# A change to a kernel

A Trainium2 kernel in raw Bass. Each change is traced through the code before it is run; then its result is given, and at the end why.

## The inputs

From the reference program:

~~~python
D_MODEL = 1024
BATCH = 1
SEQ = 256
DEPTH = 2
CHUNK = 64
N_A = DEPTH // 2
N_B = DEPTH - N_A
N_DENSE = (DEPTH + 1) // 2
N_MOE = DEPTH // 2
GMLP_CHUNK = 128
A_FFN = 6 * D_MODEL
A_HALF = A_FFN // 2
A_GROUPS = 8
A_GROUP_DIM = A_HALF // A_GROUPS
B_HEAD_DIM = 64
B_HEADS = D_MODEL // B_HEAD_DIM
Q_BLOCK = 128
D_FF = ((8 * D_MODEL // 3 + 255) // 256) * 256
N_EXPERTS = 8
TOP_K = 2
D_EXPERT = 7 * D_MODEL // 2
RMS_EPS = 1e-6
NEG_INF = -1e30
DEPTH_2 = 1
MIX_WIDTH = D_MODEL
ATT_HEADS = 8
ATT_HEAD_DIM = 64
ATT_W = ATT_HEADS * ATT_HEAD_DIM
ROPE_DIM = ATT_HEAD_DIM // 4
ROPE_THETA = 500000.0
MOBA_BLOCK = 256
MOBA_TOPK = 3
Q_BLOCK_2 = 64
MLSTM_HEADS = 4
MLSTM_QK_DIM = 64
MLSTM_V_DIM = 128
ML_QK_W = MLSTM_HEADS * MLSTM_QK_DIM
ML_V_W = MLSTM_HEADS * MLSTM_V_DIM
MLSTM_CHUNK = 64
D_FF_2 = 4 * D_MODEL
EPS = 1e-6
IN_SPLITS = (ATT_W, ATT_W, ATT_W, ML_QK_W, ML_QK_W, ML_V_W, ML_V_W, MLSTM_HEADS, MLSTM_HEADS)
_drawn_inputs = setup_inputs
def setup_inputs(seed=0):
    out = dict(first_inputs(seed))
    for name, value in second_inputs(seed + 1).items():
        if name != "x":
            out[name + "_2"] = value
    return out
def setup_inputs(seed=0):
    import zlib
    import numpy as np
    out = dict(_drawn_inputs(seed))
    spreads = {}
    factors = {'kv_norm_g': 8.0,
     'kv_b_f': 2.775,
     'k_norm_g': 2.831,
     'b_norm_g': 3.402,
     'q_norm_g': 8.0,
     'b_igate_2': 64.0,
     'g_mlstm_out_2': 66.917,
     'g_mix_post_2': 54.525,
     'g_mlp_pre_2': 55.826,
     'g_mlp_post_2': 84.64,
     'm_norm_g': 4.067}
    for name, (base, spread) in spreads.items():
        noise = np.random.default_rng([zlib.crc32(name.encode()), seed]).standard_normal(out[name].shape)
        drawn = base * np.exp(spread * noise) if base else spread * noise
        out[name] = __import__('jax').numpy.asarray(drawn.astype(out[name].dtype))
    for name, factor in factors.items():
        out[name] = (out[name] * factor).astype(out[name].dtype)
    return out
~~~

## The kernel

This version passes the check below. Parts that the changes do not touch are left out, as marked.

~~~python
from contextlib import ExitStack
import math
import numpy as np
import concourse.bass as bass
from concourse import mybir
ALU = mybir.AluOpType
ACT = mybir.ActivationFunctionType
F32 = mybir.dt.float32
I32 = mybir.dt.int32
U32 = mybir.dt.uint32
F32R = mybir.dt.float32r
AX_X = mybir.AxisListType.X
P = 128
S = 256
NT = S // P
# ... lines 16 to 32 left out
HD = 64
AUG = HD + 2
KA, QA = 0, HEADS * AUG
VA, GA = 2 * HEADS * AUG, 2 * HEADS * AUG + D
# ... lines 37 to 41 left out
ATT_H = 8
ML_H = 4
# ... lines 44 to 65 left out
TURN_OF = {what: g for g, what in enumerate(TURNS)}
RAW, HIGH = 8, 4
DENSE_FIRST, MOE_AFTER = {}, 97
QKVG = ("K", "Q", "V", "K", "Q", "V", "G", "G")
# ... lines 70 to 76 left out
    at = 16 * s + 4 * q + kk
# ... lines 78 to 89 left out
UNITS2 = 2 * ATT_H + 2 * ML_H
# ... lines 91 to 109 left out
DENSE_UNITS = (("av", 16), ("au", 16), ("ao", 12), ("fu", 22), ("fo", 11), ("qk", 16), ("bo", 4),
               ("pr", 12), ("po", 4), ("mu", 16), ("md", 16))
# ... lines 112 to 117 left out
assert DENSE_FIRST["pr"] == MOE_AFTER
# ... lines 119 to 132 left out
        self.eng, self.sem, self.n, self.offset = eng, sem, 0, 0
# ... lines 134 to 137 left out
def build(nc, t, out):
    with ExitStack() as ctx:
        def sb(name, shape, dt=F32):
            return ctx.enter_context(nc.sbuf_tensor(name, shape, dt))
        def sem(name):
            return ctx.enter_context(nc.semaphore(name))
        arena_at = -(-nc.sbuf_base // 32) * 32
        ctx.enter_context(nc.sbuf_tensor("arena", [P, SLOTS * SLAB + NT * ROW + 32 * S + KD * S + 8], F32))
# ... lines 146 to 155 left out
        xT_lo_all = place(KD * S, 12 * UNIT, "xT_lo_all", F32R)
        xT_sum_all = place(KD * S, 13 * UNIT, "xT_sum_all", F32)
# ... lines 158 to 160 left out
        hT_all = place(32 * S, hT_at, "hT_all", F32)
        hT_hi_all = place(32 * S, hT_at, "hT_hi_all", F32R)
        xT_all = place(KD * S, hT_at + 32 * S, "xT_all", F32)
        xT_hi_all = place(KD * S, hT_at + 32 * S, "xT_hi_all", F32R)
        e_high = place(5 * UNIT, hT_at, "e_high", F32R)
        assert 5 * UNIT == 32 * S + KD * S
# ... lines 167 to 169 left out
        causal = sb("causal", [P, S])
# ... lines 171 to 187 left out
        saved_rows = nc.dram_tensor("saved_rows", (S, D), F32, kind="Internal").ap()
# ... lines 189 to 193 left out
        hT = hT_all[:, :].rearrange("p (k s) -> p k s", s=S)
# ... lines 195 to 197 left out
        xT = xT_all[:, :].rearrange("p (k s) -> p k s", s=S)
        xT_hi = xT_hi_all[:, :].rearrange("p (k s) -> p k s", s=S)
        xT_lo = xT_lo_all[:, :].rearrange("p (k s) -> p k s", s=S)
        hT_hi = hT_hi_all[:, :].rearrange("p (k s) -> p k s", s=S)
        hT_lo = work_r[:, 0:32 * S].rearrange("p (k s) -> p k s", s=S)
        xT_sum = xT_sum_all[:, :].rearrange("p (k s) -> p k s", s=S)
        turned_p = xT_sum_all[:, 0:4 * S].rearrange("p (b s) -> p b s", b=4)
        aT_lo = work_r[:, :].rearrange("p (c n) -> p c n", c=NT)
        mixed_lo = hT_hi[:, KD:2 * KD, :]
        def p_of(u, nk):
            return xn_all[:, D + (u % 4) * S:D + (u % 4) * S + nk]
        ws_raw = hT_all[:, 24 * S:24 * S + GROUPS * P].rearrange("p (g j) -> p g j", g=GROUPS)
        x_scaled = hT_all[:, 0:KD * S].rearrange("p (k s) -> p k s", s=S)
        gain_rows = hT_all[0:74, 23 * S:23 * S + P]
        wsT = hT_all[:, 28 * S:28 * S + GROUPS * P]
        post_gain1 = work[:, 0, PROJ:PROJ + D]
        post_gain2 = ring[:, 6 * SLAB + KD * S:6 * SLAB + KD * S + D]
# ... lines 215 to 288 left out
        def columns_phase(name):
            ph = Phase(name)
            ph.full, ph.done, ph.half_used = sem(f"{name}_full"), sem(f"{name}_done"), sem(f"{name}_half_used")
# ... lines 292 to 296 left out
        av, au, fu, qk, pr, mu = (columns_phase(n) for n in ("av", "au", "fu", "qk", "pr", "mu"))
        ao, fo, bo, po, md = (rows_phase(n, 4 * d) for d, n in enumerate(("ao", "fo", "bo", "po", "md")))
        phases = (av, au, ao, fu, fo, qk, bo, pr, po, mu, md)
# ... lines 300 to 307 left out
        def consumed(eng, n):
# ... lines 309 to 315 left out
            elif u % 2:
                eng.wait_ge(ph.full, 2 * (u // 2 + 1))
# ... lines 318 to 372 left out
                                                             op0=ALU.mult, op1=ALU.subtract)
            if pieces is None or 3 in pieces:
                ins.then_inc(dense_lo, 1)
        def unit_ahead2(s, part):
            return pr.first + 2 * (s + 1) + part if s < pr.slabs - 1 else po.first + 2 * (s + 1 - pr.slabs) + part
        def scores2(u):
            m = u - 2 * ATT_H
            hd, q = (u // 2, u % 2) if m < 0 else (m % ML_H, m // ML_H)
            return hd, q, P * (q + 1)
        def weights2(u, nk):
            return xn_all[:, (u % 4) * S:(u % 4) * S + nk]
        def unit_ahead(s, part):
            return qk.first + 2 * (s + 1) + part if s < qk.slabs - 1 else bo.first + part
        def make_both(make, eng, ph, s):
            for part in range(2):
                make(eng, ph.first + 2 * s + part)
        def make_slab(make, eng, ph, s, after):
            if s < ph.slabs:
                make_both(make, eng, ph, s)
            else:
                make_both(make, eng, after, 0)
        class Attention:
            def __init__(self, name):
                self.full = sem(f"{name}_logits_full")
                self.max_ready = sem(f"{name}_max_ready")
                self.p_ready = sem(f"{name}_p_ready")
                self.out_full = sem(f"{name}_out_full")
                self.out_done = sem(f"{name}_out_done")
        att1, att2 = Attention("att1"), Attention("mix")
        head_squared = sem("head_squared")
        head_summed = sem("head_summed")
        sums_copied = sem("sums_copied")
        ones_ready = sem("ones_ready")
        heads_ready = sem("heads_ready")
        att_gated = sem("att_gated")
        weights_ready = sem("mlstm_weights_ready")
# ... lines 409 to 414 stand in the diff
        up_part_used = sem("up_part_used")
        up_full = sem("up_full")
        up_read = sem("up_read")
        e_silu_ready = sem("e_silu_ready")
        down_used = sem("down_used")
        y_full = sem("y_full")
        y_hi_ready = sem("y_hi_ready")
        y_lo_ready = sem("y_lo_ready")
        gather_full = sem("gather_full")
        gathered = [sem("gathered_s"), sem("gathered_v")]
        scatter_full = sem("scatter_full")
        scatter_added = sem("scatter_added")
        pick_ready = sem("pick_ready")
        token_ready = sem("token_ready")
        rows_saved = sem("rows_saved")
        rows_asked = sem("rows_asked")
        rows_landed = sem("rows_landed")
        index_full = sem("index_full")
        index_ready = sem("index_ready")
        e_turned = sem("e_turned")
        e_turned_hi = sem("e_turned_hi")
        e_turned_lo = sem("e_turned_lo")
        y_hi = work_r[:, 0:D]
        routeT = work_r[:, 1024:1280]
        pick = work_all[:, 1280:1536].rearrange("p (c s) -> p c s", c=NT)
        y_lo = work_r[:, 1536:2560]
        e_silu = work_all[:, 2560:3072]
        e_hid = work_all[:, 3072:4096].rearrange("p (b n) -> p b n", b=2)
        e_hT_hi = work_r[:, 4096:5120].rearrange("p (b n) -> p b n", b=2)
        e_hT_lo = work_r[:, 5120:6144].rearrange("p (b n) -> p b n", b=2)
        xg_hi = work_r[:, 6144:6144 + KD * P]
        xg_lo = work_r[:, 7168:7168 + KD * P]
        COLS = 2 * E + 1
        best = routing[:, 0:16].rearrange("p (c e) -> p c e", c=NT)
        row_gains = xn[:, 1, :]
        unused = work_all[:, 6144:6144 + D]
# ... lines 451 to 528 left out
        def second_head_copy(copy, mul, g, bank):
            if g < 12:
                dst = hT[0:HD, 2 * g:2 * g + 2, :]
                src = bank[0:HD, :].rearrange("p (h s) -> p h s", h=2)
                if g < 4 or g >= 10:
                    return mul(dst, src, HD ** -0.5)
                return copy(dst, src)
            return copy(hT[0:2, 2 * g:2 * g + 2, :], bank[0:2, :].rearrange("p (h s) -> p h s", h=2))
        block = ctx.enter_context(nc.Block())
        @block.sync
        def _(sp):
            f_in_pairs = t["f_w_in"][0].rearrange("(k p) (b n) -> p k b n", p=P, b=2)
            columns = {"av": (a_in, A_HALF), "au": (a_in, 0), "pr": (w_in2, 0), "mu": (w_up2, 0)}
            by_rows = {"ao": a_out, "fo": f_out, "bo": b_out, "po": w_out2, "md": w_down2}
            def qk_columns(s):
                what = QKVG[s]
                at = (D if what in "VG" else 0) + BANK * QKVG[:s].count(what)
                return kv_w if what in "KV" else b_in, at - s * BANK
# ... lines 547 to 624 left out
        def _(pool):
# ... lines 626 to 633 left out
            nc.gpsimd.affine_select(out=causal[:, :], in_=causal[:, :], compare_op=ALU.is_ge, fill=MASKED, base=P,
                                    pattern=[[-1, S]], channel_multiplier=1).then_inc(consts_ready, 1)
# ... lines 636 to 645 left out
                              ("mlp2", t["g_mlp_pre_2"][0])):
                pool.dma_start(row(name, KD), src.rearrange("(k p) -> k p", p=P)).then_inc(gain_rows_landed, 16)
            pool.dma_start(gain_rows[GC["mix"] + 4:GC["mix"] + 8, :],
                          t["g_mlstm_out_2"][0].rearrange("(k p) -> k p", p=P)).then_inc(gain_rows_landed, 16)
            pool.dma_start(row("bs", GROUPS), t["a_b_spatial"][0]).then_inc(gain_rows_landed, 16)
            pool.dma_start(gain_rows[GC["kq"]:GC["kq"] + 1, 0:HD], t["k_norm_g"].rearrange("(a n) -> a n", a=1)
                          ).then_inc(gain_rows_landed, 16)
            pool.dma_start(gain_rows[GC["kq"] + 1:GC["kq"] + 2, 0:HD], t["q_norm_g"]).then_inc(gain_rows_landed, 16)
            pool.dma_start(ws_raw, t["a_w_spatial"][0].rearrange("g i j -> i g j")).then_inc(spatial_landed, 16)
            pool.dma_start(w_forget[:, :, :], kv_w[:, :, 2 * D:2 * D + HEADS]).then_inc(small_landed, 16)
            pool.dma_start(w_router[:, :, :], t["m_w_router"][0].rearrange("(k p) n -> p k n", p=P)
                          ).then_inc(small_landed, 16)
            pool.dma_start(w_if[:, :, :], w_in2[:, :, PROJ:PROJ + 2 * ML_H]).then_inc(small_landed, 16)
            pool.dma_start(b_forget[:, :], t["kv_b_f"].rearrange("(a n) -> a n", a=1).to_broadcast([P, HEADS])
                          ).then_inc(small_landed, 16)
            pool.dma_start(b_if[:, 0:ML_H], t["b_igate_2"].to_broadcast([P, ML_H])).then_inc(small_landed, 16)
            pool.dma_start(b_if[:, ML_H:2 * ML_H], t["b_fgate_2"].to_broadcast([P, ML_H])).then_inc(small_landed, 16)
            pool.dma_start(pos_i[:, :], t["positions_2"][0].rearrange("(c p) -> p c", p=P),
                          allow_slow_non_contiguous=True).then_inc(small_landed, 16)
            nc.gpsimd.iota(token[:, :], pattern=[[P, NT]], base=0, channel_multiplier=1,
                           allow_small_or_imprecise_dtypes=True).then_inc(token_ready, 1)
            pool.wait_ge(att1.out_full, 2 * HEADS)
            pool.dma_start(row_gains, t["m_norm_g"].to_broadcast([P, D])).then_inc(row_gains_landed, 16)
            pool.wait_ge(bo.used, 2)
            nc.gpsimd.memset(y_hi.bitcast(F32), 0.0)
            nc.gpsimd.memset(y_lo.bitcast(F32), 0.0).then_inc(y_lo_ready, 1)
            nc.gpsimd.memset(routeT.bitcast(F32), 0.0).then_inc(y_lo_ready, 1)
            pool.wait_ge(xn_ready, 4)
            for c in range(NT):
                pool.dma_start(saved_rows[c * P:(c + 1) * P, :], xn[:, c, :]).then_inc(rows_saved, 16)
            pool.wait_ge(rows_saved, 16 * NT)
            pool.wait_ge(rounds_ready, 1)
            rounds = pool.value_load(rounds_i[0:1, 0:1], min_val=1, max_val=2)
            with pool.Fori(0, rounds * E) as it:
                pool.wait_ge(index_ready, it + 1)
                pool.wait_ge(gather_full, it * 2 + 2)
# ... lines 682 to 687 stand in the diff
            roots = [0]
            def take_root(w):
                roots[0] += 1
                act.wait_ge(variance_ready, roots[0])
                nc.scalar.activation(root[:, 0:w], variance[:, 0:w], ACT.Sqrt).then_inc(root_ready, 1)
            act.dma_start(gain_rows[0:KD, :], t["a_norm_g"][0].rearrange("(k p) -> k p", p=P)).then_inc(first_rows_landed, 16)
            def odd_turn(tf, tc, g, copy):
                act.wait_ge(tf, g + 1)
                copy(T[1]).then_inc(tc[1], 1)
            def square(c, ready=None, junk=None):
                if ready is not None:
                    act.wait_ge(h_ready, ready)
                nc.scalar.activation(xn[:, c, :] if junk is None else junk, h[:, c, :], ACT.Square, accum_out=ss[:, c:c + 1]).then_inc(squares_ready, 1)
            def high_turn(tf, g, c, gc):
                for j in range(2):
                    act.wait_ge(tf, g + j + 1)
                    at = slice(c * P, (c + 1) * P)
                    if gc is None:
                        ins = nc.scalar.copy(xT_hi[:, 4 * j:4 * j + 4, at], T[j][:, :].rearrange("p (k s) -> p k s", k=4))
                    else:
                        for k in range(4 * j, 4 * j + 4):
                            ins = nc.scalar.mul(xT_hi[:, k, at], T[j][:, k % 4 * P:(k % 4 + 1) * P], gains[:, gc + k:gc + k + 1])
                    ins.then_inc(split_copied, 1)
            def norm(ready, tf, base, gc, after=None):
                if after is not None:
                    make_both(make_high, act, after, 0)
                for c in range(NT):
                    high_turn(tf, base + 2 * c, c, gc)
                    square(c, ready + 2 * c + 2)
                    take_root(1)
            def scaled_high(c):
                for j in range(2):
                    act.wait_ge(scaled_ready, 2 * c + j + 1)
                    at = slice(c * P, (c + 1) * P)
                    nc.scalar.copy(xT_hi[:, 4 * j:4 * j + 4, at], x_scaled[:, 4 * j:4 * j + 4, at]).then_inc(split_copied, 1)
            base = 0
# ... lines 724 to 738 left out
            def high_norm_copies(tf, base, gc):
                for j in range(4):
                    act.wait_ge(tf, base + j + 1)
                    if gc is None:
                        nc.scalar.copy(xT_hi_all[:, 2 * j * S:2 * (j + 1) * S], T[j % 2][:, :]).then_inc(split_copied, 1)
                        continue
                    for k in (2 * j, 2 * j + 1):
                        ins = nc.scalar.mul(xT_hi[:, k, :], T[j % 2][:, (k % 2) * S:(k % 2 + 1) * S], gains[:, gc + k:gc + k + 1])
                    ins.then_inc(split_copied, 1)
            def gelu_v(s, c):
                act.wait_ge(av.full, 2 * s + c + 1)
# ... lines 750 to 767 left out
            for s in range(au.slabs):
# ... lines 769 to 772 left out
                for c in range(NT):
                    n = 2 * s + c
                    act.wait_ge(au.full, n + 1)
# ... lines 776 to 784 left out
            def silu(s, c):
                n = 2 * s + c
                act.wait_ge(fu.full, n + 1)
# ... lines 788 to 810 left out
            def qk_copy(s, c):
                n = 2 * s + c
                what, half = QKVG[s], QKVG[:s].count(QKVG[s])
                act.wait_ge(qk.full, n + 1)
                if s == 0:
                    act.wait_ge(rstd_ready, 4 + c + 1)
                if what in "KQ":
                    at = (KA if what == "K" else QA) + 8 * half * AUG
                    dst = work[:, c, at:at + 8 * AUG].rearrange("p (h e) -> p h e", e=AUG)[:, :, 0:HD]
                    nc.scalar.mul(dst, G[c][:, :].rearrange("p (h e) -> p h e", e=HD), rstd[:, c:c + 1])
# ... lines 821 to 824 left out
                elif what == "V":
# ... lines 826 to 831 left out
            def head_copy(p, i):
# ... lines 833 to 835 left out
                nc.scalar.mul(hT[0:AUG, at:at + 2, :], T[g % 2][0:AUG, :].rearrange("p (h s) -> p h s", h=2),
                              gains[0:AUG, GC["kq"] + p % 2:GC["kq"] + p % 2 + 1]).then_inc(turned_copied[g % 2], 1)
            def step(u):
                w = u - 2
                if 0 <= w < 2 * HEADS:
# ... lines 841 to 844 left out
                    nk = P * (w % 2 + 1)
                    nc.scalar.copy(turned_p[:, w % 4, 0:nk], T[g % 2][:, 0:nk]).then_inc(turned_copied[g % 2], 1)
                if u < 2 * HEADS:
                    nk = P * (u % 2 + 1)
                    act.wait_ge(att1.max_ready, u + 1)
                    nc.scalar.activation(p_of(u, nk), G[2 + u % 2][:, 0:nk], ACT.Exp, scale=-1.0,
# ... lines 851 to 881 left out
            def router_copy(c):
                odd_turn(turned, turned_copied, base + 2 * c + 1, lambda bank: nc.scalar.copy(
                    xT[:, 4:8, c * P:(c + 1) * P], bank[:, :].rearrange("p (k s) -> p k s", k=4)))
# ... lines 885 to 900 left out
            def e_turn(it, what):
                g = TURN_OF[what]
                act.wait_ge(e_turned, it * len(TURNS) + g + 1)
                if what == "route":
                    ins = nc.scalar.copy(routeT, T[1][:, 0:2 * P])
                else:
                    expert_hidden_free(act, it, what)
                    ins = nc.scalar.copy(e_hT_hi[:, what % 2, :], T[g % 2][:, :])
# ... lines 909 to 912 left out
            with act.Fori(0, rounds * E) as it:
                for n in range(0, UNITS, 2):
                    kind, s, part = UNITS_OF[n]
                    for ahead in (n + LEAD, n + LEAD + 1):
                        e_make_hi(act, it, ahead)
                        if (kind, s, ahead) == ("down", DOWNS - 2, n + LEAD):
                            gather_copy(it + 1)
                            e_turn(it, DOWNS - 1)
                    if kind == "up" and part == 0 and s:
                        e_turn(it, s - 1)
                        if s == 1:
                            e_turn(it, "route")
                    if kind == "up" and part:
                        act.wait_ge(up_full, it * UPS + s + 1)
                        act.wait_ge(up_read, it * UPS + s + 2)
                        nc.scalar.activation(e_silu, G[2 * (s % 2)][:, :], ACT.Silu).then_inc(e_silu_ready, 1)
                act.wait_ge(scatter_full, it * 4 + 4)
                for b in range(2):
                    act.wait_ge(y_full, it * 2 + b + 1)
                    nc.scalar.copy(y_hi[:, b * BANK:(b + 1) * BANK], SM[b][:, :]).then_inc(y_hi_ready, 1)
            base = 0
            norm(12, turned2, base, GC["pre2"])
            act.dma_start(post_gain1, t["g_mix_post_2"].to_broadcast([P, D])).then_inc(post_landed[0], 16)
            base += 4
            pr_base = base
            def pr_copy(s, c):
                act.wait_ge(pr.full, 2 * s + c + 1)
                if s == 0:
                    act.wait_ge(rstd_ready, 8 + c + 1)
                dst = work[:, c, s * BANK:(s + 1) * BANK]
                if s < pr.slabs - 1:
                    nc.scalar.mul(dst, G[c][:, :], rstd[:, c:c + 1]).then_inc(pr.done, 1)
                else:
                    act.wait_ge(half_rstd_ready, 2)
                    nc.scalar.activation(dst, G[c][:, :], ACT.Tanh, scale=half_rstd[:, c:c + 1]).then_inc(pr.done, 1)
            def turn2_copies(at):
# ... lines 949 to 954 stand in the diff
                    g = TURN2_NO[what]
                    act.wait_ge(turned2, pr_base + g + 1)
                    nc.scalar.copy(hT_hi[:, 0:4, what[1] * P:(what[1] + 1) * P],
                                   T[g % 2][:, :].rearrange("p (k s) -> p k s", k=4)).then_inc(split_copied, 1)
            def step2(u):
                w = u - 2
                if 0 <= w < UNITS2:
                    g, nk = TURN2_NO["p", w], scores2(w)[2]
                    act.wait_ge(turned2, pr_base + g + 1)
                    if w >= 4:
                        act.wait_ge(att2.out_full, w - 3)
                    nc.scalar.copy(turned_p[:, w % 4, 0:nk], T[g % 2][:, 0:nk]).then_inc(turned2_copied[g % 2], 1)
                if u < UNITS2:
                    nk = scores2(u)[2]
                    act.wait_ge(att2.max_ready, u + 1)
                    if u < 2 * ATT_H:
                        ins = nc.scalar.activation(weights2(u, nk), G[2 + u % 2][:, 0:nk], ACT.Exp, scale=-1.0,
                                                   bias=nmax[:, u:u + 1], accum_out=rowsum[:, u:u + 1])
                    else:
                        ins = nc.scalar.activation(weights2(u, nk), G[2 + u % 2][:, 0:nk], ACT.Exp, scale=-1.0, bias=nmax[:, u:u + 1])
                    ins.then_inc(att2.p_ready, 1)
                if u == UNITS2 - 1:
                    nc.scalar.activation(expm, nmax[:, 2 * ATT_H:UNITS2], ACT.Exp).then_inc(expm_ready, 1)
                w = u - 4
                if 2 * ATT_H <= w < UNITS2:
                    hd, q, _ = scores2(w)
                    act.wait_ge(att2.out_done, w + 1)
                    m = w - 2 * ATT_H
                    if m >= 4:
                        act.wait_ge(out_squared, m - 3)
                    nc.scalar.activation(xn[:, 1, m % 4 * ML_V:(m % 4 + 1) * ML_V], work[:, q, 512 + hd * ML_V:512 + (hd + 1) * ML_V], ACT.Square,
                                         accum_out=hss[:, m:m + 1]).then_inc(out_squared, 1)
            for at in range(OUT_AT + 8):
                s, q, kk = at // 16, at // 4 % 4, at % 4
                if (q, kk) == (0, 0) and s:
# ... lines 990 to 992 left out
                if s == pr.slabs or q % 2 == 0:
                    make_high(act, unit_ahead2(s, q if s == pr.slabs else q // 2), (kk,))
# ... lines 995 to 1009 left out
            def post_norm_squares(full, c):
                for b in (2 * c, 2 * c + 1):
                    act.wait_ge(down_full, full + b + 1)
# ... lines 1013 to 1033 left out
            def relu(s, c):
                n = 2 * s + c
                act.wait_ge(mu.full, n + 1)
# ... lines 1037 to 1054 left out
        def _(pe):
# ... lines 1056 to 1082 left out
            def chunks(bank, x, c, w, n):
                for k in range(KD):
                    ins = nc.tensor.matmul(bank[:, 0:n], x[:, k, c * P:(c + 1) * P], w[:, k, :], start=(k == 0), stop=(k == KD - 1))
                return ins
            def three_products(bank, x_hi, x_lo, w_hi, w_lo, start, stop):
                nc.tensor.matmul(bank, x_hi, w_hi, start=start, stop=False)
                nc.tensor.matmul(bank, x_hi, w_lo, start=False, stop=False)
                return nc.tensor.matmul(bank, x_lo, w_hi, start=False, stop=stop)
# ... lines 1091 to 1095 left out
            def split_first(ph, tc, base, other_tile, late=0):
                for c in range(NT):
                    for part in range(2):
# ... lines 1099 to 1108 left out
                        if part:
                            ins.then_inc(ph.full, 1)
# ... lines 1111 to 1114 left out
            def split_use(ph, s, between=None):
                for part in range(2):
# ... lines 1117 to 1119 left out
                    for c in range(NT):
# ... lines 1121 to 1128 left out
                        if part:
                            ins.then_inc(ph.full, 1)
# ... lines 1131 to 1174 left out
            def keep_busy(bank, n):
                for _ in range(n):
                    nc.tensor.transpose(bank[:, 0:P], ident[:, :], ident[:, :])
# ... lines 1178 to 1190 left out
            def first_slab():
                for part in range(2):
# ... lines 1193 to 1199 left out
                    ins.then_inc(av.full if part else raw_used, 1)
                    if part == 0:
                        second_tile()
                for part in range(2):
# ... lines 1204 to 1206 left out
                    for kk in range(4):
                        k = 4 * part + kk
                        at = slice(kk * GDIM, (kk + 1) * GDIM)
                        ins = three_products(G[1][:, 0:GDIM], xT_hi[:, k, P:S], xT_lo[:, k, P:S], w_hi[:, at], w_lo[:, at],
                                             k == 0, k == KD - 1)
                    ins.then_inc(av.full if part else av.half_used, 1)
# ... lines 1213 to 1281 left out
            def head_turns(p, i):
                pe.wait_ge(heads_ready, p + 1)
                at = (QA if p % 2 else KA) + (8 * (p // 2) + 2 * i) * AUG
                turn(tf, tc, qk_base + TURN_NO[p, i],
                     [work[:, c, at + e * AUG:at + (e + 1) * AUG] for e in range(2) for c in range(NT)])
            def step(u):
                if u < 2 * HEADS:
                    hd, q = u // 2, u % 2
                    nk = P * (q + 1)
# ... lines 1291 to 1294 left out
                    nc.tensor.matmul(G[2 + u % 2][:, 0:nk], hT[0:AUG, HEADS + hd, q * P:(q + 1) * P], hT[0:AUG, hd, 0:nk],
                                     start=True, stop=True).then_inc(att1.full, 1)
# ... lines 1297 to 1301 left out
                if 0 <= w < 2 * HEADS:
                    hd, q = w // 2, w % 2
# ... lines 1304 to 1307 left out
                    if hd % 8 == 0 and q == 0:
                        pe.wait_ge(qk.done, 2 * 3 * (hd // 8 + 1))
                    if w >= 2:
                        pe.wait_ge(att1.out_done, w - 1)
                    for k in range(q + 1):
                        ins = nc.tensor.matmul(SM[q][:, 0:HD], turned_p[:, w % 4, k * P:(k + 1) * P],
                                               work[:, k, VA + hd * HD:VA + (hd + 1) * HD], start=(k == 0), stop=(k == q))
# ... lines 1315 to 1318 left out
            for s in range(qk.slabs):
                for q in range(4):
# ... lines 1321 to 1328 left out
                    for kk in range(4):
# ... lines 1330 to 1333 left out
                        if kk == 3 and part:
                            ins.then_inc(qk.full, 1)
# ... lines 1336 to 1406 left out
            def scatter(c, full, banks):
                for b in range(2):
                    at = slice(b * BANK, (b + 1) * BANK)
                    nc.tensor.matmul(banks[b][:, :], routeT[:, c * P:(c + 1) * P], y_hi[:, at], start=True, stop=False)
                    nc.tensor.matmul(banks[b][:, :], routeT[:, c * P:(c + 1) * P], y_lo[:, at], start=False, stop=True
                                     ).then_inc(full, 1)
            def e_turn(it, what):
                g = TURN_OF[what]
                if what == "route":
                    pe.wait_ge(pick_ready, it + 1)
                    blocks = [pick[:, c, :] for c in range(NT)]
                else:
                    if what == 3:
                        pe.wait_ge(index_ready, it + 1)
                    pe.wait_ge(up_read, it * UPS + what + 3)
                    blocks = [e_hid[:, what % 2, k * P:(k + 1) * P] for k in range(4)]
# ... lines 1423 to 1487 left out
            for b in range(2):
                pe.wait_ge(y_lo_ready, rounds * (2 * E) + 2)
                pe.wait_ge(gathered[b], rounds * (2 * E) + 2)
            pe.wait_ge(e_turned_hi, rounds * (E * len(TURNS)))
            scatter(0, last_scatter, SM)
            scatter(1, last_scatter, G[2:4])
            tf, tc = turned2, turned2_copied
            base = 0
            pe.wait_ge(e_turned_lo, rounds * (E * DOWNS))
            def added_turns2(ready, base, c):
                tile_turns(tf, tc, base, c, ready)
            pr_base = base + 4
            def gate_sums():
                pe.wait_ge(logf_ready, 2)
                running_sums(pe, xn[:, 1, 576:576 + 8].rearrange("p (c n) -> p c n", c=NT), ML_H).then_inc(small_full, 1)
            def turns2_at(at):
                what, *which = TURNS2_AT.get(at, ("",))
                for n in which:
                    if what == "att":
                        pe.wait_ge(att2.out_done, 2 * ATT_H)
                        blocks = [work[:, n, k * P:(k + 1) * P] for k in range(4)]
                    elif n < 12:
                        if n < 8:
                            pe.wait_ge(roped, n // 4 + 1)
                        else:
                            pe.wait_ge(pr.done, 2 * MIXED_AT)
                        first = n * 2 * HD if n < 8 else MQ + (n - 8) * 2 * HD
                        blocks = [work[:, c, first + e * HD:first + (e + 1) * HD] for e in range(2) for c in range(NT)]
                    else:
                        pe.wait_ge(aug_ready, 1)
                        first = 640 + 2 * (2 * (n - 12))
                        blocks = [xn[:, 1, first + 2 * e + 16 * c:first + 2 * e + 16 * c + 2] for e in range(2) for c in range(NT)]
                    turn(tf, tc, pr_base + TURN2_NO[what, n], blocks)
            def step2(u):
                if u < UNITS2:
# ... lines 1523 to 1528 stand in the diff
                    if 2 <= u < 2 * ATT_H + 2:
                        pe.wait_ge(att2.p_ready, u - 1)
# ... lines 1531 to 1542 stand in the diff
                if 0 <= w < UNITS2:
                    if w < 2 * ATT_H:
                        pe.wait_ge(att2.p_ready, w + 1)
                    else:
                        pe.wait_ge(weights_ready, w - 2 * ATT_H + 1)
                    nk = scores2(w)[2]
                    turn(tf, tc, pr_base + TURN2_NO["p", w], [weights2(w, nk)[:, k * P:(k + 1) * P] for k in range(nk // P)])
                w = u - 3
                if 0 <= w < UNITS2:
                    hd, q, nk = scores2(w)
                    g = pr_base + TURN2_NO["p", w]
                    pe.wait_ge(tc[g % 2], g // 2 + 1)
                    if w == 0:
                        pe.wait_ge(small_full, 5)
                        pe.wait_ge(aug_ready, 1)
                        pe.wait_ge(pr.done, 2 * 3)
                    if w == 2 * ATT_H:
                        pe.wait_ge(pr.done, 2 * 5)
                    if w >= 2:
                        pe.wait_ge(att2.out_done, w - 1)
                    width, first = (HD, V2) if w < 2 * ATT_H else (ML_V, MV)
                    for k in range(nk // P):
                        ins = nc.tensor.matmul(SM[w % 2][:, 0:width], turned_p[:, w % 4, k * P:(k + 1) * P],
                                               work[:, k, first + hd * width:first + (hd + 1) * width],
                                               start=(k == 0), stop=(k == nk // P - 1))
                    ins.then_inc(att2.out_full, 1)
            added_turns2(12, base, 0)
            for at in range(OUT_AT):
                s, q, kk = at // 16, at // 4 % 4, at % 4
                c, part = q // 2, q % 2
                n = pr.first + 2 * s + part
                w_hi, w_lo = high_place(n), low_place(n)
                if kk == 0:
                    split_ready(n)
                    if s == 0:
                        pe.wait_ge(tc[part], base // 2 + c + 1)
                    elif part == 0:
                        pe.wait_ge(pr.done, 2 * (s - 1) + c + 1)
# ... lines 1581 to 1584 left out
                if kk == 3 and part:
                    ins.then_inc(pr.full, 1)
                elif kk == 3 and c:
                    ins.then_inc(pr.half_used, 1)
# ... lines 1589 to 1608 left out
            def mixed_ready(what, c):
                g = pr_base + TURN2_NO[what, c]
# ... lines 1611 to 1620 left out
            for at in range(OUT_AT, OUT_AT + 8):
# ... lines 1622 to 1625 left out
                if u == 0 and kk == 0:
                    pe.wait_ge(pr.done, 2 * pr.slabs - 1 + b)
# ... lines 1628 to 1658 left out
        def _(dve):
# ... lines 1660 to 1707 left out
            def low_norm_copies(tc, gc):
                for j in range(4):
                    dve.wait_ge(split_copied, high_parts[0] + j + 1)
                    if gc is None:
                        at = slice(2 * j * S, 2 * (j + 1) * S)
                        ins = V.tensor_tensor(xT_lo_all[:, at], T[j % 2][:, :], xT_hi_all[:, at].bitcast(F32), ALU.subtract)
                    else:
                        for k in (2 * j, 2 * j + 1):
                            ins = V.scalar_tensor_tensor(out=xT_lo[:, k, :], in0=T[j % 2][:, (k % 2) * S:(k % 2 + 1) * S],
# ... lines 1717 to 1748 left out
            def add_down(full, c):
                for b in (2 * c, 2 * c + 1):
                    dve.wait_ge(down_full, full + b + 1)
# ... lines 1752 to 1779 left out
            dve.wait_ge(av.full, 1)
# ... lines 1781 to 1784 left out
            def other_gains():
# ... lines 1786 to 1790 left out
                V.tensor_scalar(gains[0:HD, at:at + 1], gains[0:HD, at:at + 1], HD ** -0.5, None, ALU.mult).then_inc(gains_ready, 1)
# ... lines 1792 to 1893 left out
            heads = lambda c, at: work[:, c, at:at + HEADS * AUG].rearrange("p (h e) -> p h e", e=AUG)
            z = xn[:, 1, 512:544].rearrange("p (c n) -> p c n", c=NT)
            for which, at in enumerate((KA, QA)):
                for c in range(NT):
                    ins = V.memset(heads(c, at)[:, :, HD + 1 - which:HD + 2 - which], 1.0)
# ... lines 1899 to 1908 left out
            def head_sums(s, c):
                p = HEAD_SLABS.index(s)
                dve.wait_ge(qk.done, 2 * s + c + 1)
                sq = xn[:, 0, c * BANK:(c + 1) * BANK].rearrange("p (h e) -> p h e", e=HD)
                V.tensor_reduce(head_ss[:, p * 16 + 8 * c:p * 16 + 8 * (c + 1)], sq, AX_X, ALU.add).then_inc(head_summed, 1)
            def head_variance(p):
                roots[0] += 1
                dve.wait_ge(head_summed, 2 * p + 2)
                V.tensor_scalar(variance[:, 0:16], head_ss[:, p * 16:(p + 1) * 16], 1.0 / HD, EPS, ALU.mult, ALU.add
                                ).then_inc(variance_ready, 1)
            def head_norms(p):
# ... lines 1920 to 1932 left out
                for c in range(NT):
                    mine = heads(c, QA if which else KA)[:, 8 * half:8 * (half + 1), :]
                    x = mine[:, :, 0:HD]
                    V.tensor_tensor(x, x, r[:, 8 * c:8 * (c + 1)].rearrange("p (h e) -> p h e", e=1).to_broadcast([P, 8, HD]), ALU.mult)
                    part = cum[:, c * HEADS + 8 * half:c * HEADS + 8 * (half + 1)].rearrange("p (h e) -> p h e", e=1)
                    if which:
                        ins = V.tensor_copy(mine[:, :, HD + 1:HD + 2], part)
                    else:
                        ins = V.tensor_scalar(mine[:, :, HD:HD + 1], part, -1.0, None, ALU.mult)
                ins.then_inc(heads_ready, 1)
            def head_copy(p, i):
# ... lines 1944 to 1946 left out
                V.tensor_scalar(hT[0:AUG, at:at + 2, :], T[g % 2][0:AUG, :].rearrange("p (h s) -> p h s", h=2),
                                gains[0:AUG, GC["kq"] + p % 2:GC["kq"] + p % 2 + 1], None, ALU.mult).then_inc(tc[g % 2], 1)
            out_of = lambda hd, q: work[:, q, QA + hd * HD:QA + (hd + 1) * HD]
            def step(u):
                if u < 2 * HEADS:
                    q = u % 2
                    nk = P * (q + 1)
                    dve.wait_ge(att1.full, u + 1)
                    V.tensor_tensor_reduce(out=G[2 + q][:, 0:nk], in0=G[2 + q][:, 0:nk], in1=causal[:, P * (1 - q):S],
# ... lines 1956 to 1958 left out
                if 0 <= w < 2 * HEADS:
                    hd, q = w // 2, w % 2
# ... lines 1961 to 1963 left out
                    V.tensor_scalar(out_of(hd, q), SM[q][:, 0:HD], rinv[:, w:w + 1], 0.5, ALU.mult, ALU.mult).then_inc(att1.out_done, 1)
# ... lines 1965 to 2011 left out
            def router_copy(c):
                even_turn(tf, tc, base + 2 * c, lambda bank: V.tensor_copy(
                    xT[:, 0:4, c * P:(c + 1) * P], bank[:, :].rearrange("p (k s) -> p k s", k=4)))
# ... lines 2015 to 2131 left out
            z2 = xn[:, 1, 512:520].rearrange("p (c n) -> p c n", c=NT)
            gi = xn[:, 1, 608:616].rearrange("p (c n) -> p c n", c=NT)
            bsum, minus_bsum = head_ss[:, 0:8], head_ss[:, 8:16]
            def gate_sums():
                dve.wait_ge(small_full, 4)
                for c in range(NT):
                    for to, at in ((gi, 0), (z2, ML_H)):
                        ins = V.scalar_tensor_tensor(out=to[:, c, :], in0=SM[0][:, 2 * ML_H * c + at:2 * ML_H * c + at + ML_H],
                                                     scalar=rstd[:, c:c + 1], in1=b_if[:, at:at + ML_H], op0=ALU.mult, op1=ALU.add)
                ins.then_inc(z_ready, 1)
            def gate_columns():
                dve.wait_ge(small_full, 5)
                two = xn[:, 1, 640:672].rearrange("p (c w h e) -> p c w h e", c=NT, w=2, e=2)
                steps.then(V.memset(xn[:, 1, 640:672], 1.0))
                steps.then(V.tensor_copy(bsum, SM[1][:, 0:2 * ML_H]))
                V.tensor_scalar(minus_bsum, bsum, -1.0, None, ALU.mult)
                for c in range(NT):
                    B = bsum[:, ML_H * c:ML_H * (c + 1)].rearrange("p (h e) -> p h e", e=1)
                    V.tensor_copy(two[:, c, 0, :, 0:1], B)
                    ins = V.tensor_tensor(two[:, c, 1, :, 1:2], gi[:, c, :].rearrange("p (h e) -> p h e", e=1), B, ALU.subtract)
                ins.then_inc(aug_ready, 1)
            def rotate(s):
                dve.wait_ge(pr.done, 2 * s)
                if s == 1:
                    dve.wait_ge(sines_ready, 1)
                tmp = [xn[:, 0, n * P:(n + 1) * P].rearrange("p (c h e) -> p c h e", c=NT, e=ROPE_HALF) for n in range(4)]
                mine = work[:, :, (s - 1) * BANK:s * BANK].rearrange("p c (h e) -> p c h e", e=HD)
                table = lambda n: rope[:, n, :].rearrange("p (c o e) -> p c o e", c=NT, o=1).to_broadcast([P, NT, ATT_H, ROPE_HALF])
                x1, x2 = mine[:, :, :, 0:ROPE_HALF], mine[:, :, :, ROPE_HALF:2 * ROPE_HALF]
                V.tensor_tensor(tmp[0], x1, table(6), ALU.mult)
                V.tensor_tensor(tmp[1], x2, table(5), ALU.mult)
                V.tensor_tensor(tmp[2], x2, table(6), ALU.mult)
                steps.then(V.tensor_tensor(tmp[3], x1, table(5), ALU.mult))
                V.tensor_tensor(x1, tmp[0], tmp[1], ALU.subtract)
                V.tensor_tensor(x2, tmp[2], tmp[3], ALU.add).then_inc(roped, 1)
            def turn2_copies(at):
# ... lines 2168 to 2173 stand in the diff
                elif what[0] == "att":
                    g, c = TURN2_NO[what], what[1]
                    high_parts[0] += 1
                    dve.wait_ge(split_copied, high_parts[0])
                    V.tensor_tensor(mixed_lo[:, 0:4, c * P:(c + 1) * P], T[g % 2][:, :].rearrange("p (k s) -> p k s", k=4),
                                    hT_hi[:, 0:4, c * P:(c + 1) * P].bitcast(F32), ALU.subtract).then_inc(tc[g % 2], 1)
            def step2(u):
                if u < UNITS2:
                    q, nk = scores2(u)[1:]
                    m = u - 2 * ATT_H
                    dve.wait_ge(att2.full, u + 1)
                    V.tensor_tensor_reduce(out=G[2 + u % 2][:, 0:nk], in0=G[2 + u % 2][:, 0:nk], in1=causal[:, P * (1 - q):S],
                                           scale=-1.0, scalar=-MASKED if m < 0 else minus_bsum[:, m:m + 1], op0=ALU.add, op1=ALU.min,
                                           accum_out=nmax[:, u:u + 1]).then_inc(att2.max_ready, 1)
                w = u - 1
                if 2 * ATT_H <= w < UNITS2:
                    nk = scores2(w)[2]
                    dve.wait_ge(att2.p_ready, w + 1)
                    V.tensor_tensor_reduce(out=weights2(w, nk), in0=G[2 + w % 2][:, S:S + nk], in1=weights2(w, nk), scale=1.0, scalar=0.0,
                                           op0=ALU.mult, op1=ALU.add, accum_out=rowsum[:, w:w + 1]).then_inc(weights_ready, 1)
                w = u - 3
                if 0 <= w < UNITS2:
                    hd, q, _ = scores2(w)
                    if w < 2 * ATT_H:
                        dve.wait_ge(att2.p_ready, w + 1)
                        steps.then(V.reciprocal(rinv[:, w:w + 1], rowsum[:, w:w + 1]))
                        dve.wait_ge(att2.out_full, w + 1)
                        ins = V.tensor_scalar(work[:, q, hd * HD:(hd + 1) * HD], SM[w % 2][:, 0:HD], rinv[:, w:w + 1], None, ALU.mult)
                    else:
                        dve.wait_ge(att2.out_full, w + 1)
                        ins = V.tensor_copy(work[:, q, 512 + hd * ML_V:512 + (hd + 1) * ML_V], SM[w % 2][:, 0:ML_V])
                    ins.then_inc(att2.out_done, 1)
            def out_gate(c):
                dve.wait_ge(pr.done, 2 * (pr.slabs - 1) + c + 1)
                steps.then(V.tensor_scalar(work[:, c, MO:MO + BANK], work[:, c, MO:MO + BANK], 1.0, 0.5, ALU.add, ALU.mult))
            def mixed_variance(c):
                at, mine = slice(2 * ATT_H + ML_H * c, 2 * ATT_H + ML_H * (c + 1)), slice(ML_H * c, ML_H * (c + 1))
# ... lines 2211 to 2220 left out
            def mixed_scale(c):
                at = slice(2 * ATT_H + ML_H * c, 2 * ATT_H + ML_H * (c + 1))
# ... lines 2223 to 2230 left out
                for hd in range(ML_H):
                    rows = work[:, c, 512 + hd * ML_V:512 + (hd + 1) * ML_V]
                    V.scalar_tensor_tensor(out=rows, in0=rows, scalar=inv[:, hd:hd + 1],
                                           in1=work[:, c, MO + hd * ML_V:MO + (hd + 1) * ML_V],
# ... lines 2235 to 2244 left out
            for at in range(OUT_AT + 8):
# ... lines 2246 to 2248 left out
                if s == pr.slabs:
# ... lines 2250 to 2274 left out
            make_low(dve, unit_ahead2(pr.slabs, 1))
# ... lines 2276 to 2330 left out
def kernel(**inputs):
# ... lines 2332 to 2339 left out
    out = nc.dram_tensor("out_0_dram", (1, S, D), F32, kind="ExternalOutput").ap()
# ... lines 2341 to 2343 left out
~~~

## The check

Each version is built for the chip and then run in the instruction-level simulator with its race detector on. The run must end, and the outputs must be finite and agree with the reference within bounds. A version can fail by a data race, a semaphore race, a deadlock, NaN or inf, wrong values, a read of memory that it has not written, or a refusal by the build. The simulator fills memory that was never written with NaN and refuses most reads of bytes that still belong to an earlier tile.

## Change 1, to the kernel above

~~~diff
--- before.py
+++ after.py
@@ -409,6 +409,7 @@
         expm_ready = sem("expm_ready")
         out_squared = sem("out_squared")
         roped = sem("roped")
+        rows_cleared = sem("rows_cleared")
         e_landed = [sem(f"expert_landed{j}") for j in range(SLOTS)]
         e_hi = sem("expert_hi")
         e_lo = sem("expert_lo")
@@ -682,6 +683,10 @@
                 pool.sem_inc(rows_asked, 1)
                 pool.indirect_dma_start(xn[:, 0, :], None, saved_rows, bass.IndirectOffsetOnAxis(token_of[:, :], 0)
                                         ).then_inc(rows_landed, 16)
+            pool.wait_ge(pr.full, 2)
+            nc.gpsimd.memset(hT[HD:AUG, 0:24, :], 0.0).then_inc(rows_cleared, 1)
+            pool.wait_ge(rows_cleared, 1)
+            nc.gpsimd.memset(hT[0:AUG, 24:32, :], 0.0).then_inc(rows_cleared, 1)
         @block.scalar
         def _(act):
             steps = Steps(act, scalar_step)
@@ -949,6 +954,8 @@
                 what = TURNS2_AT.get(at - 1, ("",))
                 if what[0] == "h":
                     g = TURN2_NO["h", what[2]]
+                    if what[2] >= 12:
+                        act.wait_ge(rows_cleared, 2)
                     act.wait_ge(turned2, pr_base + g + 1)
                     second_head_copy(nc.scalar.copy, nc.scalar.mul, what[2], T[g % 2]).then_inc(turned2_copied[g % 2], 1)
                 elif what[0] == "att":
@@ -1523,6 +1530,7 @@
                     hd, q, nk = scores2(u)
                     bank = G[2 + u % 2]
                     if u == 0:
+                        pe.wait_ge(rows_cleared, 2)
                         copied(tc, pr_base + TURN2_NO["h", 7] + 1)
                     if u == 2 * ATT_H:
                         copied(tc, pr_base + TURN2_NO["h", 11] + 1)
@@ -1531,12 +1539,12 @@
                     elif u >= 2:
                         pe.wait_ge(weights_ready, u - 2 * ATT_H - 1)
                     if u < 2 * ATT_H:
-                        ins = nc.tensor.matmul(bank[:, 0:nk], hT[0:HD, hd, q * P:(q + 1) * P], hT[0:HD, ATT_H + hd, 0:nk],
+                        ins = nc.tensor.matmul(bank[:, 0:nk], hT[0:AUG, hd, q * P:(q + 1) * P], hT[0:AUG, ATT_H + hd, 0:nk],
                                                start=True, stop=True)
                     else:
-                        nc.tensor.matmul(bank[:, 0:nk], hT[0:2, 24 + hd, q * P:(q + 1) * P], hT[0:2, 28 + hd, 0:nk],
+                        nc.tensor.matmul(bank[:, 0:nk], hT[0:AUG, 24 + hd, q * P:(q + 1) * P], hT[0:AUG, 28 + hd, 0:nk],
                                          start=True, stop=True)
-                        ins = nc.tensor.matmul(bank[:, S:S + nk], hT[0:HD, 16 + hd, q * P:(q + 1) * P], hT[0:HD, 20 + hd, 0:nk],
+                        ins = nc.tensor.matmul(bank[:, S:S + nk], hT[0:AUG, 16 + hd, q * P:(q + 1) * P], hT[0:AUG, 20 + hd, 0:nk],
                                                start=True, stop=True)
                     ins.then_inc(att2.full, 1)
                 w = u - 2
@@ -2168,6 +2176,8 @@
                 what = TURNS2_AT.get(at - 1, ("",))
                 if what[0] == "h":
                     g = TURN2_NO["h", what[1]]
+                    if what[1] >= 12:
+                        dve.wait_ge(rows_cleared, 2)
                     dve.wait_ge(tf, pr_base + g + 1)
                     second_head_copy(V.tensor_copy, lambda o, i_, s_: V.tensor_scalar(o, i_, s_, None, ALU.mult),
                                      what[1], T[g % 2]).then_inc(tc[g % 2], 1)
~~~

### Trace

1. The hunks in order.
 - Semaphore `rows_cleared` is added beside `roped`.
 - At the end of the Pool program, after the expert `Fori`, come `wait_ge(pr.full, 2)`, a memset of `hT[HD:AUG, 0:24, :]`, a wait for `rows_cleared` 1, and a memset of `hT[0:AUG, 24:32, :]`. Each memset increments `rows_cleared` by 1.
 - ScalarE `turn2_copies` waits for `rows_cleared` 2 when `what[2] >= 12`.
 - TensorE `step2` waits for `rows_cleared` 2 at `u == 0`.
 - Three score matmuls change contraction from `0:HD` or `0:2` to `0:AUG`, over `hT` slots 0..15, 24..31 and 16..23. They write G[2] and G[3].
 - VectorE `turn2_copies` waits likewise when `what[1] >= 12`.

2. Legality of the memsets. HD is 64 and AUG is 66. The first memset starts at partition 64 and covers 2 partitions, slots 0..23. The second starts at partition 0 and covers 66 partitions, slots 24..31. Both targets are SBUF, which Pool may write; the PSUM ban does not apply. Both use `hT`, the F32 view, and both score operands use the same view. Contraction 66 is at most 128, and both operands start at partition 0. The first layer's matmul has the shape `hT[0:AUG, HEADS + hd, ...]` by `hT[0:AUG, hd, ...]`. No new buffer is taken, so there is no space sum.

3. Are all newly read bytes written?
 - Unit u = 0 has hd 0, q 0, nk 128. It reads slots 0 and 8, rows 0..65. Rows 0..63 come from `second_head_copy` for g = 0 and g = 4 (`hT[0:HD, 2 * g:2 * g + 2, :]`). Rows 64 and 65 come from memset 1.
 - Unit u = 15 has hd 7, q 1, and reads slots 7 and 15. Memset 1 covers them too.
 - Unit u = 16 is m = 0, hd 0, q 0. It reads slots 24 and 28, rows 0..65, then slots 16 and 20.
 - Unit u = 23 is m = 7, hd 3, q 1, slots 27 and 31, then 19 and 23.
 - Slots 16..23 rows 64 and 65 fall in memset 1's 0:24. Slots 24..31 rows 2..65 fall in memset 2, while rows 0 and 1 come from the copy for g = 12..15, `hT[0:2, 2 * g:2 * g + 2, :]`, i.e. slots 24..31.
 Every row has a writer.

4. Do the values hold? Rows 64 and 65 are zero on both operands, so the sums over the first 64 rows gain 0 × 0. For the gate product, rows 2..65 are zero on both sides. Without the clear these rows could hold old expert data, but both operands of every product are covered by the clears. The sums stay what the two-row and 64-row products gave.

5. Can memset 2 erase rows 0 and 1 after they were copied? Those rows are written by ScalarE for `what[2]` in 12..15 and by VectorE for `what[1]` in 12..15. Each engine waits for `rows_cleared` 2 before the copy. Count 2 is reached only when both memsets have completed, because each adds 1. A copy with g < 12 goes to rows 0..63 of slots 0..23. Memset 1 touches rows 64..65 there, and memset 2 touches other slots. The unguarded copies therefore share no byte with either memset. This closes on `if what[2] >= 12` and `if what[1] >= 12`, with g = 11 ending at slot 23.

6. Does TensorE see the cleared rows? `pe.wait_ge(rows_cleared, 2)` stands at u == 0, before the first matmul, and later units are on the same queue. Rows 0 and 1 of slots 24..31 are released by the copy counts, `copied(tc, ... TURN2_NO["h", 11] + 1)` at u = 16. The hunk leaves that wait in place, and the copies themselves follow the clears. The exact turn order is in omitted lines, but the set of turns waited for is unchanged.

7. What used the `hT` bytes before the memsets? `e_high` is placed at `hT_at`, 5 units over `hT_all` and `xT_all`, and holds the expert weights' high parts. ScalarE writes it, VectorE may read it for the low parts, and TensorE reads it. Pool waits for `pr.full` 2.
 - In slab 0 of `pr` the increment falls at `kk == 3 and part`, once for c = 0 and once for c = 1. Count 2 is therefore the end of slab 0.
 - Matmuls start and complete in program order per the Trainium skill's TensorE page, so every expert matmul has finished.
 - The ScalarE loop also works ahead with `e_make_hi(act, it, ahead)`, possibly past the last expert, and TensorE might never consume those writes. In slab 0, however, TensorE waits for `tc[part]` at `base // 2 + c + 1`. Those turned-bank copies come from the norm that follows the loop, where VectorE works after ScalarE's `split_copied`. ScalarE's and VectorE's queues are strict FIFO, so the ahead work on both lies behind those increments.
 The chain to Pool is complete on the printed waits.

8. Later writers of `hT` rows include `hT_hi[:, 0:4, ...]` on ScalarE and `mixed_lo[:, 0:4, ...]` (slots 8..11) on VectorE, over all 128 partitions. They follow the "att" turns, which TensorE issues only after `att2.out_done` 16, well after its `rows_cleared` wait. No such write can meet a memset. Widened reads of units 16..23 are in slots 16..31, outside slots 0..15, where the "att" writes and the mixed parts (`hT_hi` 0..7, `mixed_lo` 8..15) go. Attention units 0..15 are finished by then, so their rows 64 and 65 are not overwritten under a read.

9. Is there a semaphore race on `rows_cleared`? Waiting for 1 can be met only by memset 1, since memset 2 is issued after that wait on the same queue. Waiting for 2 needs both. Nothing clears the semaphore. `pr.full` has one incrementing engine, and a `>= 2` wait is met by its second increment or any later value.

10. Can the waits close a cycle? Pool needs slab 0 of `pr` to finish. TensorE's only new wait is at `step2(0)`, after turns needing `roped`. `rotate(s)` waits for `pr.done` 2s, and for s = 1 that value is 2, which itself follows `pr.full` 2. TensorE's wait is therefore past Pool's trigger.
 The copies for g >= 12 could block ScalarE or VectorE. Their turns need `aug_ready`, which follows `small_full` 5. The table `TURNS2_AT` is in omitted lines, so the position of these turns is not printed. Slab 0 consumes weights made before this loop, because `unit_ahead2(s, part)` at s = 0 gives slab 1. A stalled copy could hold slab 0 only if slab 0 needed that copy or work queued behind it, such as for another turn inside slab 0 in the same bank, and no printed line shows that. Memory on the Pool side is also free: its `Fori` must end first, and TensorE already waits for `gathered` and `y_lo_ready` totals that follow the last expert.

11. Neighbours on Pool. Before the new lines the last work is the indirect DMA into `xn[:, 0, :]`, in other bytes. The two memsets touch disjoint ranges and have a wait between them, so the unordered Q7 cores of the GPSIMD page do not matter. PSUM use is unchanged: for u >= 16 the two groups in one bank use columns 0:nk and S:S+nk. The first is finished by a single matmul before the second's start flag clears bits, not data.

12. Weighing. The riskiest new access is memset 2 over rows 0 and 1 of slots 24..31, beside the copies that fill them; `wait_ge(rows_cleared, 2)` before those copies closes it. The reuse of the `e_high` bytes closes on `pool.wait_ge(pr.full, 2)`. What remains is the unprinted position of the turns for g >= 12 and any unprinted scratch use of `hT`. The printed lines point to a version that passes.

Verdict before the run: it passes the check (chance of passing: 86 in 100).

### Result

The version passed the check. It also gave the right result on a Trainium2 chip.

## Why change 1 passed

A near version failed with a data race:

~~~text
RaceCondition: Serialization hazard (Pool instruction with Q7 core 0 writing SBUF partitions 64-79 then Pool instruction with Q7 core 4 writing SBUF partitions 64-79): the earlier instruction is Pool instruction #54 and engine Pool is only synchronized with Pool instructions through #43 when the current instruction issues; two Q7 cores both reading, or both writing, the same 16 SBUF partitions at the same time can corrupt data and hang the Pool engine (seen on trn2 hardware). Make the Pool engine wait for the earlier instruction's completion before it issues the current one.
Earlier instruction:
[cut]
~~~

From that version to this one:

~~~diff
--- before.py
+++ after.py
@@ -686,4 +686,5 @@
             pool.wait_ge(pr.full, 2)
             nc.gpsimd.memset(hT[HD:AUG, 0:24, :], 0.0).then_inc(rows_cleared, 1)
+            pool.wait_ge(rows_cleared, 1)
             nc.gpsimd.memset(hT[0:AUG, 24:32, :], 0.0).then_inc(rows_cleared, 1)
         @block.scalar
~~~

The easiest place to break was the pair of neighbouring Pool memsets. `hT[HD:AUG, 0:24, :]` starts at partition 64, so core 0 writes partitions 64 and 65. `hT[0:AUG, 24:32, :]` starts at partition 0 and spans 66 partitions, so cores 0 to 4 work and core 4 writes 64 and 65. The slots differ, so no byte is shared, yet two cores write within the same 16 partitions.

Without `pool.wait_ge(rows_cleared, 1)` core 4 may start while core 0 is still writing. The near version lacks only that line. Its message names core 0, then core 4, on partitions 64-79, and says Pool is synchronized with its own instructions only through #43 while the earlier one is #54. The wait orders the second memset after the first one's completion.

The deciding rule comes from the message: no two cores at once both reading, or both writing, one group of 16 partitions. The Trainium skill's GPSIMD page adds that consecutive Pool instructions are no barrier.

The guarded copies, the `pr.full` wait and the `u == 0` wait keep the rest in order.

The trace in hindsight. The forecast was right. Step 11 decided it: it cites the wait between the memsets. But it sets "disjoint ranges" beside that wait as a reason, never counts the cores from each start partition, and so misses that core 0 and core 4 meet on 64-79. Disjoint bytes alone fail, as the near run shows.

Step 12 is false in "The riskiest new access is memset 2 over rows 0 and 1": the place shown to break is rows 64 and 65 of the two memsets, closed by `wait_ge(rows_cleared, 1)`.

Step 10 rested on the unprinted `TURNS2_AT`, and step 7 on VectorE's unprinted copies after the loop, so its claim that the chain is "complete on the printed waits" is false. The pass settles the doubts about a deadlock and about scratch use of `hT`; the chip run also gave the right result.

To carry over. When two consecutive Pool compute instructions start at different partitions, count the Q7 cores from each start.
